# Two-layer model: average-pooling mixer, state-space mixer, MLPs and RMS norms

A Trainium2 kernel in raw Bass, and a series of changes to it. Each change is traced through the code, then its result is given.

The kernel keeps a 512-token residual in `h` as eight feature tiles and passes it through a pooling mixer, an MLP, a state-space mixer and a second MLP. SyncE streams weight units into the two slots of `raw`; ScalarE rounds them into `whi`, Pool writes the remainder into `wlo`, and TensorE forms each product with these weights from three matmuls in `three`. In the opening phase VectorE and ScalarE normalise the token-major copy `xn` chunk by chunk, and TensorE multiplies it by the banded matrices in `pools`, accumulating onto banks that zero matmuls have set up. Several early buffers (`xn`, `junk`, `pools`, `zeros`) share bytes with later ones such as `act_hi` and `act_lo`. Each engine runs its own instruction stream, and named semaphores counted with `then_inc` and `wait_ge` order every handover.

## The inputs

The reference program's inputs, by name, type and shape:

~~~text
x: float32 [1, 512, 1024]
norm_mix_g: float32 [2, 1024]
norm_mlp_g: float32 [2, 1024]
pool_w: float32 [1, 4, 256, 256]
pool_b: float32 [1, 1024]
pool_scale: float32 [1, 1024]
ssm_w_in: float32 [1, 1024, 5152]
ssm_conv_w: float32 [1, 4, 3072]
ssm_conv_b: float32 [1, 3072]
ssm_dt_bias: float32 [1, 32]
ssm_a_log: float32 [1, 32]
ssm_d: float32 [1, 32]
ssm_norm_g: float32 [1, 2048]
ssm_w_out: float32 [1, 2048, 1024]
mlp_w1: float32 [2, 1024, 4096]
mlp_w2: float32 [2, 4096, 1024]
final_g: float32 [1024]
~~~

## The kernel

This version passes the check below. Parts that the changes do not touch are left out, as marked.

~~~python
from contextlib import ExitStack
import concourse.bass as bass
from concourse import mybir
from concourse.alu_op_type import AluOpType as ALU
F32 = mybir.dt.float32
F32R = mybir.dt.float32r
BF16 = mybir.dt.bfloat16
ACT = mybir.ActivationFunctionType
P = 128
TOK = 512
D_MODEL = 1024
KD = D_MODEL // P
D_FF = 4096
WINDOWS = (2, 4, 8, 16)
REACH = 16
HEADS, HD, GROUPS, CHUNKS, CONV_K = 32, 64, 4, 4, 4
HPG = HEADS // GROUPS
GT = HPG * HD // P
D_INNER = HEADS * HD
CONVS = GT + 2
EPS = 1e-5
N_SOFT = 7
U_POOL = 0
U_MLP0 = 2
BLK = 16
U_SSM = U_MLP0 + 64
U_GROUP = U_SSM + 7
PER_GROUP = GT + CONVS
U_OUT = U_SSM + 1 + 4 * PER_GROUP
U_MLP1 = U_OUT + 16
UNITS = U_MLP1 + 64
A_MLP0 = 2
A_SSM = A_MLP0 + 48
A_OUT = A_SSM + 1 + 4 * PER_GROUP
A_MLP1 = A_OUT + 16
COLS = {}
_at = 0
for _name, _n in (("g0", 8), ("g1", 8), ("g2", 8), ("g3", 8), ("gf", 8), ("pool_b", 8),
                  ("pool_scale", 8), ("conv_w", 96), ("conv_b", 24), ("norm_g", 16), ("skip", 16),
                  ("dt_bias", 32), ("a_log", 32)):
    COLS[_name] = _at
    _at += _n
N_PARAMS = _at
CHUNK_AFTER = {2: 0, 4: 1, 6: 2, 8: 3}
CHUNK_AFTER_LAST = {2: 0, 4: 1, 5: 2, 6: 3}
SEGMENT_AT = {0: 0, 2: 1, 4: 2, 6: 3}
SEGMENT_AT_LAST = {0: 0, 2: 1, 4: 2, 5: 3}
T_GATE, T_SQ, T_STAT = 0, 1, 4
T_NORM, T_NORM_LAST = (6, 8), (6, 7)
def tok_after(last):
    return 0
def build(nc, xt, x_tok, pooling, weights, params, consts, out_t):
    ctx = ExitStack()
    with ctx:
        sem = lambda name: ctx.enter_context(nc.semaphore(name))
        at = [nc.sbuf_base + 63 & ~63]
        def sb(name, shape, dtype=F32, offset=None):
            size = 4
            for n in shape[1:]:
                size *= n
            where = at[0] if offset is None else offset
            if offset is None:
                at[0] += size + 31 & ~31
            t = nc.alloc_sbuf_tensor_at(name, shape, dtype, offset=where)
            return t, where
        h, _ = sb("residual", [P, KD, TOK])
        xhi, _ = sb("x_hi", [P, KD, TOK], F32R)
        xhi_f = xhi[:, :, :].bitcast(F32)
        xlo, o_xlo = sb("x_lo", [P, KD, TOK], F32R)
        hg, _ = sb("scaled_residual", [P, KD, TOK], F32, o_xlo)
        act_hi, o_hi = sb("act_hi", [P, BLK, TOK], F32R)
        act_hi_f = act_hi[:, :, :].bitcast(F32)
        act_lo, o_lo = sb("act_lo", [P, BLK, TOK], F32R)
        yx, _ = sb("y_accumulated", [P, BLK, TOK], F32, o_lo)
        zs, _ = sb("z_silu", [P, BLK, TOK], F32, o_hi)
        xact, _ = sb("x_conv", [P, GT, TOK], F32, o_hi + 12 * TOK * 4)
        xn, _ = sb("x_token", [P, CHUNKS, D_MODEL], F32, o_hi)
        junk, _ = sb("x_token_squares", [P, D_MODEL], F32, o_lo)
        pools, _ = sb("pooling_matrices", [P, len(WINDOWS), 2 * (P + REACH)], F32, o_lo + 4 * D_MODEL)
        zeros, _ = sb("zeros", [P, TOK], BF16, o_lo + 4 * D_MODEL + 8 * len(WINDOWS) * (P + REACH))
        raw, _ = sb("w_raw", [P, 2, 1024])
        whi, _ = sb("w_hi", [P, 2, 1024], F32R)
        whi_f = whi[:, :, :].bitcast(F32)
        wlo, _ = sb("w_lo", [P, 2, 1024], F32R)
        prm, _ = sb("params", [P, N_PARAMS])
        cst, _ = sb("constants", [P, 3 * P])
        ones, upper, ident = (cst[:, i * P:(i + 1) * P] for i in range(3))
        r_tok, _ = sb("rstd_token", [P, CHUNKS])
        bias, _ = sb("pool_bias", [P, KD])
        tmp, _ = sb("tmp", [P, 2, TOK])
        sq, o_sq = sb("squares", [P, GT, TOK])
        ssq, _ = sb("square_sum", [P, TOK])
        rstd, _ = sb("rstd", [P, TOK])
        pre, _ = sb("conv_in", [P, CONV_K - 1 + TOK])
        bf, _ = sb("b_feature", [P, TOK])
        cf, _ = sb("c_feature", [P, GROUPS, TOK])
        xdt, _ = sb("x_dt", [P, CHUNKS, TOK])
        bt, _ = sb("b_token", [P, CHUNKS, P])
        cbm, _ = sb("cb_masked", [P, CHUNKS, P])
        dec, _ = sb("x_dt_decayed", [P, 2, TOK])
        mbuf, _ = sb("m", [P, 2, HPG * P])
        e2, _ = sb("decay_in", [P, 2, GT, P])
        state, _ = sb("state", [P, TOK])
# ... lines 104 to 124 left out
        acs_dram = nc.dram_tensor("acs_scratch", [GROUPS, CHUNKS, HPG, P], F32).ap()
        eacs_dram = nc.dram_tensor("eacs_scratch", [GROUPS, CHUNKS, HPG, P], F32).ap()
        bank = [ctx.enter_context(nc.psum_tensor(f"bank{i}", [P, TOK], F32)) for i in range(8)]
        acc = bank[0:2]
        XT_BANK = (bank[2], bank[4], bank[5], bank[6])
        b_misc, b_yd, b_yo, b_st, b_stat = bank[3], bank[4], bank[5], bank[6], bank[7]
        x_landed = [sem(f"x_landed{m}") for m in range(KD)]
        xtok_landed = [sem(f"x_token_landed{c}") for c in range(CHUNKS)]
# ... lines 133 to 138 left out
        mix_ready = sem("mix_ready")
        bias_ready = sem("pool_bias_ready")
        biased = sem("x_biased")
        biased_pool = sem("x_biased_pool")
        params_landed = sem("params_landed")
        consts_landed = sem("consts_landed")
        raw_landed = [sem("raw_landed0"), sem("raw_landed1")]
# ... lines 146 to 206 left out
        out_written = sem("out_written")
        def col(name, i, n=1):
            return prm[:, bass.ds(COLS[name] + i, n)]
        prep_from = [None, None, (h_done, 8), (acc_drained, A_OUT + 8), (h_done, 24)]
        gains = ["g0", "g1", "g2", "g3", "gf"]
        sq_base = [None, 0, 8, 32, 40]
        add_base = [None, 1, 10, 31, 40]
        stat_of = [None, 0, 1, 6, 7]
        SSM_SQ, SSM_ADD, SSM_STAT = 16, 18, 2
        block = ctx.enter_context(nc.Block())
        @block.sync
        def _(sp):
            def load_weights(c, r=0):
                if c >= 2:
                    sp.wait_ge(lo_ready, 2 * (c - 1) + 2 * r)
                sp.dma_start(raw[:, c % 2, :], weights[bass.ds(c + r, 1), :, :].rearrange("a p n -> (a p) n")
                             ).then_inc(raw_landed[c % 2], 16)
            def load_acs(g, c):
                sp.dma_start(mbuf[:, c % 2, :],
                             acs_dram[bass.ds(g, 1), c, :, :].rearrange("g h t -> g (h t)")
                             .to_broadcast([P, HPG * P])).then_inc(m_landed[c % 2], 16)
            def load_exp_acs(g, c):
                heads = eacs_dram[bass.ds(g, 1), c, :, :].rearrange("g (i two) t -> g two i t", two=2)
                for half in range(2):
                    sp.dma_start(e2[64 * half:64 * half + 64, c % 2, :, :],
                                 heads[:, half, :, :].to_broadcast([64, GT, P])).then_inc(e_landed[c % 2], 16)
            for c in range(CHUNKS):
                sp.dma_start(xn[:, c, :], x_tok[c, :, :]).then_inc(xtok_landed[c], 16)
            load_weights(0)
            for m in range(KD):
                if m == 2:
                    load_weights(1)
                sp.dma_start(h[:, m, :], xt[m, :, :]).then_inc(x_landed[m], 16)
            sp.dma_start(cst[:, :], consts).then_inc(consts_landed, 16)
            with sp.Fori(0, (U_GROUP - 1) // 2 - 1) as i:
                load_weights(2, 2 * i)
                load_weights(3, 2 * i)
            load_weights(U_GROUP - 1)
            load_weights(U_GROUP)
            sp.wait_ge(acsf_ready, 1)
            sp.wait_ge(decays, 3)
            for g in range(GROUPS):
                for src, dst in ((acs_f, acs_dram), (eacs_f, eacs_dram)):
                    sp.dma_start(dst[g].rearrange("c h t -> h c t"),
                                 src[g * HPG:(g + 1) * HPG, :].rearrange("h (c t) -> h c t", c=CHUNKS)
                                 ).then_inc(scratch, 16)
            load_weights(U_GROUP + 1)
            load_weights(U_GROUP + 2)
            sp.wait_ge(scratch, 2 * GROUPS * 16)
            load_acs(0, 0)
            def group_loads(g, r, first=False, last=False):
                after = {c: t for t, c in (CHUNK_AFTER_LAST if last else CHUNK_AFTER).items()}
                for t in range(PER_GROUP):
                    load_weights(U_GROUP + 3 + t, r)
                    if t == 0:
                        if not first:
                            sp.wait_ge(yd_ready, 4 * g)
                        load_acs(g, 1)
                    if t == 1:
                        if not first:
                            sp.wait_ge(y_done, 4 * g)
                        load_exp_acs(g, 1)
                        load_exp_acs(g, 2)
                    for c in (2, 3):
                        if t == after[c - 2] + 1:
                            sp.wait_ge(yd_ready, 4 * g + c - 1)
                            load_acs(g, c)
                    if t == after[1] + 2:
                        sp.wait_ge(y_done, 4 * g + 2)
                        load_exp_acs(g, 3)
                    if not last and t == after[2] + 1:
                        sp.wait_ge(yd_ready, 4 * g + 3)
                        load_acs(g + 1, 0)
            group_loads(0, 0, first=True)
            with sp.Fori(1, GROUPS - 1) as g:
                group_loads(g, PER_GROUP * g)
            group_loads(GROUPS - 1, PER_GROUP * (GROUPS - 1), last=True)
            rest = U_GROUP + 3 + 4 * PER_GROUP
            with sp.Fori(0, (UNITS - rest) // 2) as i:
                load_weights(rest, 2 * i)
                load_weights(rest + 1, 2 * i)
            for u in range(rest + (UNITS - rest) // 2 * 2, UNITS):
                load_weights(u)
            for m in range(KD):
                sp.wait_ge(out_ready, m + 1)
                sp.dma_start(out_t[m, :, :], hg[:, m, :]).then_inc(out_written, 16)
            sp.wait_ge(out_written, 16 * KD)
        @block.scalar
        def _(act):
            act.dma_start(pools[:, :, :], pooling).then_inc(pools_landed, 16)
            act.dma_start(prm[:, :], params).then_inc(params_landed, 16)
            def round_half(c, half, r=0):
                if isinstance(r, int) and c + r >= UNITS:
                    return
                if half == 0:
                    act.wait_ge(raw_landed[c % 2], 16 * (c // 2 + 1) + 8 * r)
                if c >= 2:
                    act.wait_ge(wt_used, 2 * (c - 2) + half + 1 + 2 * r)
                part = slice(512 * half, 512 * half + 512)
                act.activation(whi[:, c % 2, part], raw[:, c % 2, part], ACT.Copy).then_inc(hi_ready, 1)
            def round_weights(c, r=0):
                round_half(c, 0, r)
                round_half(c, 1, r)
            def square(m, slot):
                act.activation(sq[:, slot, :], h[:, bass.ds(m, 1), :].rearrange("p a t -> p (a t)"),
                               ACT.Square).then_inc(sq_ready, 1)
            def prepare(n, m, slot, last=False):
                if slot is not None:
                    act.wait_ge(ssq_added, add_base[n] + m - 1)
                s, count = prep_from[n] if n > 1 else (acc_drained, 0) if m < 2 else (pool_added, -2)
                act.wait_ge(s, count + m + 1)
                if last and isinstance(m, int) and m == KD - 1:
                    square(m, slot)
                if last:
                    act.activation(hg[:, bass.ds(m, 1), :], h[:, bass.ds(m, 1), :], ACT.Copy,
                                   scale=col(gains[n], m)).then_inc(hg_ready, 1)
                else:
                    act.activation(xhi[:, bass.ds(m, 1), :], h[:, bass.ds(m, 1), :], ACT.Copy,
                                   scale=col(gains[n], m)).then_inc(xhi_ready, 1)
                if slot is not None and not (last and isinstance(m, int) and m == KD - 1):
                    square(m, slot)
            def root(k, buf=r_tok):
                act.wait_ge(stat_drained, k + 1)
                act.activation(buf[:, :], buf[:, :], ACT.Sqrt).then_inc(sqrt_done, 1)
            act.wait_ge(ssq_added, 1)
            act.activation(tmp[:, 0, 0:1], ssq[:, 0:1], ACT.Sqrt)
            for c in range(CHUNKS):
                act.wait_ge(xtok_landed[c], 16)
                act.activation(junk[:, :], xn[:, c, :], ACT.Square, accum_out=r_tok[:, c:c + 1]
                               ).then_inc(sum_ready, 1)
                act.wait_ge(tok_mean, c + 1)
                act.activation(r_tok[:, c:c + 1], r_tok[:, c:c + 1], ACT.Sqrt).then_inc(tok_root, 1)
            act.wait_ge(params_landed, 16)
            def pooled(m):
                act.wait_ge(mix_ready, m + 1)
                act.activation(xhi[:, m, :], bank[m][:, :], ACT.Copy, scale=col("g0", m)
                               ).then_inc(pooled_hi, 1)
            def add_bias(m):
                act.wait_ge(x_landed[m], 16)
                act.activation(h[:, m, :], h[:, m, :], ACT.Identity, bias=bias[:, m:m + 1]).then_inc(biased, 1)
            round_weights(0)
            for m in range(6):
                pooled(m)
            act.wait_ge(bias_ready, 1)
            add_bias(0)
            add_bias(1)
            round_weights(1)
            add_bias(2)
            add_bias(3)
            pooled(6)
            pooled(7)
            add_bias(4)
            prepare(1, 0, None)
            prepare(1, 1, None)
            round_half(2, 0)
            prepare(1, 2, None)
            prepare(1, 3, None)
            round_half(2, 1)
            for m in range(4, KD):
                prepare(1, m, None)
            round_weights(3)
            def mlp(u0, blk_base, n, n_next):
                for blk in range(2):
                    hid = blk_base + 16 * blk
                    with act.Fori(0, BLK // 2) as i:
                        for e in range(2):
                            round_weights(u0 + 32 * blk + e + 2, 2 * i)
                            if blk == 0 and e == 0:
                                act.wait_ge(ssq_added, add_base[n] + i)
                                square(i, 0)
                            act.wait_ge(hid_sq_ready, hid + e + 1 + 2 * i)
                            act.activation(act_hi[:, bass.ds(2 * i + e, 1), :], tmp[:, e:e + 1, :],
                                           ACT.Copy).then_inc(hid_hi_ready, 1)
                    def down(i, r):
                        for e in range(4):
                            round_weights(u0 + 32 * blk + BLK + e + 2, r)
                            if blk == 1 and e % 2:
                                prepare(n_next, 2 * i + e // 2, e // 2, n_next == 4)
# ... lines 385 to 388 left out
            def silu(dst, slot):
                act.activation(dst, tmp[:, slot:slot + 1, :], ACT.Silu).then_inc(silu_done, 1)
            def conv_silu(g, q):
# ... lines 392 to 395 left out
                if q >= 2:
                    act.wait_ge(silu_done, PER_GROUP * g + q + 1)
                    act.activation(yx[:, bass.ds(GT * g + q - 2, 1), :], xact[:, q - 2:q - 1, :], ACT.Copy,
                                   scale=col("skip", GT * g + q - 2)).then_inc(skip_ready, 1)
            round_weights(U_SSM + 2)
            root(1, rstd)
            act.activation(exp_a[:, :], col("a_log", 0, HEADS), ACT.Exp).then_inc(dt_exp, 1)
            round_weights(U_SSM + 3)
            act.wait_ge(dt_na, 1)
# ... lines 405 to 415 left out
            def exp_segments(g, c):
                act.wait_ge(seg_ready, 4 * g + c + 1)
                act.activation(mbuf[:, c % 2, :], mbuf[:, c % 2, :], ACT.Exp).then_inc(exp_done, 1)
            def group_squares(g):
                act.wait_ge(gated, g + 1)
                for i in range(GT):
                    act.activation(sq[:, i:i + 1, :], yx[:, bass.ds(GT * g + i, 1), :],
                                   ACT.Square).then_inc(sq_ready, 1)
            def group(g, r, first=False, last=False):
                sched = CHUNK_AFTER_LAST if last else CHUNK_AFTER
                segs = SEGMENT_AT_LAST if last else SEGMENT_AT
# ... lines 427 to 463 left out
        def _(pool):
            pool.memset(pre[:, 0:CONV_K - 1], 0.0).then_inc(pads_clear, 1)
            def split_half(c, half, r=0):
                if isinstance(r, int) and c + r >= UNITS:
                    return
                pool.wait_ge(hi_ready, 2 * c + half + 1 + 2 * r)
                part = slice(512 * half, 512 * half + 512)
                pool.tensor_tensor(wlo[:, c % 2, part], raw[:, c % 2, part], whi_f[:, c % 2, part],
                                   ALU.subtract).then_inc(lo_ready, 1)
            def split_weights(c, r=0):
                split_half(c, 0, r)
                split_half(c, 1, r)
            def clear_sum(n):
                if n > 1:
                    pool.wait_ge(stat_ready, stat_of[n])
                pool.memset(ssq[:, :], 0.0).then_inc(ssq_added, 1)
            def add_squares(n, m, slot):
                pool.wait_ge(sq_ready, sq_base[n] + m + 1)
                pool.wait_ge(ssq_added, add_base[n] + m)
                pool.tensor_tensor(ssq[:, :], ssq[:, :], sq[:, slot, :], ALU.add).then_inc(ssq_added, 1)
            clear_sum(1)
            split_weights(0)
            split_weights(1)
            pool.wait_ge(bias_ready, 1)
            for m in range(5, KD):
                pool.wait_ge(x_landed[m], 16)
                pool.tensor_tensor(h[:, m, :], h[:, m, :], bias[:, m:m + 1].to_broadcast([P, TOK]), ALU.add
                                   ).then_inc(biased_pool, 1)
            split_weights(2)
# ... lines 493 to 533 left out
            def y_residue(g, i):
                pool.wait_ge(yhi_ready, GT * g + i + 1)
                tile = bass.ds(GT * g + i, 1)
                pool.tensor_tensor(act_lo[:, tile, :], yx[:, tile, :], act_hi_f[:, tile, :],
                                   ALU.subtract).then_inc(ylo_ready, 1)
            def group(g, r, first=False, last=False):
                t_norm = T_NORM_LAST if last else T_NORM
                for t in range(PER_GROUP + (2 if last else 0)):
                    split_half(U_GROUP + 2 + t, 0, r)
# ... lines 543 to 573 left out
        def _(pe):
            def three(out, wh, wl, xh, xl, start, stop):
                pe.matmul(out, wh, xh, start=start, stop=False)
                pe.matmul(out, wh, xl, start=False, stop=False)
                return pe.matmul(out, wl, xh, start=False, stop=stop)
            def unit(c, r, out, hi, lo, tile0, start=True, stop=True, tile_wait=None, between=None):
                for k in range(8):
# ... lines 581 to 591 left out
            def accumulator(a, r=0):
                pe.wait_ge(acc_drained, a - 1 + r)
                return acc[a % 2][:, :]
            def statistic(tiles):
                pe.wait_ge(ssq_added, tiles)
                pe.matmul(b_stat[:, :], ones, ssq[:, :], start=True, stop=True).then_inc(stat_ready, 1)
            def statistic_by_token(tiles):
                pe.wait_ge(ssq_added, tiles)
                for c in range(CHUNKS):
                    last = pe.matmul(b_stat[:, c:c + 1], ssq[:, P * c:P * c + P], ones[:, 0:1],
                                     start=True, stop=True)
                last.then_inc(stat_ready, 1)
            def spread(n):
                pe.wait_ge(diag_ready, CHUNKS * (n + 1))
                pe.matmul(b_stat[:, :], ones, diag[:, :], start=True, stop=True).then_inc(spread_ready, 1)
            pe.wait_ge(zeros_ready, 1)
            for m in range(2 * KD):
                pe.matmul(bank[m % KD][:, :], zeros[:, 0:P], zeros[:, :], start=m < KD, stop=False)
            pe.wait_ge(pools_landed, 16)
            for c in range(CHUNKS):
                n = P if c == CHUNKS - 1 else P + REACH
                for m in range(KD):
                    if m % 4 == 0:
                        pe.wait_ge(xn_ready, 2 * c + m // 4 + 1)
                    o = 0 if c == 0 else P + REACH
                    last = pe.matmul(bank[m][:, P * c:P * c + n], xn[:, c, P * m:P * m + P],
                                     pools[:, m // 2, o:o + n], start=False, stop=c == CHUNKS - 1)
                    if c == CHUNKS - 1:
                        last.then_inc(mix_ready, 1)
            def pool_maps(gi):
                pe.wait_ge(lo_ready, gi + 1)
                pe.wait_ge(pooled_lo, 2 * gi + 2)
                for mt in range(2):
                    for k in range(2):
                        w = bass.ds(512 * (gi % 2) + 256 * mt + 128 * k, P)
                        last = three(bank[2 * gi + mt][:, :], whi[:, gi // 2, w], wlo[:, gi // 2, w],
                                     xhi[:, 2 * gi + k, :], xlo[:, 2 * gi + k, :], k == 0, k == 1)
                last.then_inc(wt_used, 1)
            for gi in range(4):
                pool_maps(gi)
            def mlp(u0, a0, x_base, hid_base, squares):
                for blk in range(2):
                    with pe.Fori(0, BLK // 2) as i:
                        for e in range(2):
                            out = accumulator(a0 + 24 * blk + e, 2 * i)
                            unit(u0 + 32 * blk + e, 2 * i, out, xhi, xlo, 0,
                                 tile_wait=(lambda k: pe.wait_ge(xlo_ready, x_base + k + 1)) if e == 0 else None)
                    if blk == 0:
                        statistic(squares)
                    base = hid_base + BLK * blk
# ... lines 642 to 665 left out
            for c in range(CHUNKS):
                last = pe.matmul(bank[2][0:HEADS, P * c:P * c + P], adt[:, c, :], upper, start=True, stop=True)
            last.then_inc(cum_ready, 1)
            for j in range(4, 7):
# ... lines 670 to 686 left out
            def c_chunk(g, c):
                return cf[:, bass.ds(g, 1), P * c:P * c + P].rearrange("p a t -> p (a t)")
            def chunk(g, c):
# ... lines 690 to 703 left out
                if c < CHUNKS - 1:
                    pe.wait_ge(dec_ready, 3 * g + c + 1)
                    pe.wait_ge(bt_ready, g + 1)
                    pe.matmul(b_st[:, :], bt[:, c, :], dec[:, c % 2, :], start=True, stop=True).then_inc(st_ready, 1)
            def group(g, r, first=False, last=False):
                sched = CHUNK_AFTER_LAST if last else CHUNK_AFTER
                segs = SEGMENT_AT_LAST if last else SEGMENT_AT
# ... lines 711 to 737 left out
            for c in range(CHUNKS):
                pe.matmul(bank[2 + c][:, 0:1], ssq[:, P * c:P * c + P], ones[:, 0:1], start=True, stop=False)
            pe.wait_ge(sq_ready, sq_base[4] + KD)
            for c in range(CHUNKS):
                last = pe.matmul(bank[2 + c][:, 0:1], sq[:, 1, P * c:P * c + P], ones[:, 0:1],
                                 start=False, stop=True)
            last.then_inc(stat_ready, 1)
            for c in range(CHUNKS):
# ... lines 746 to 749 left out
        def _(dve):
            steps = [0]
            def link(ins):
                steps[0] += 1
                ins.then_inc(chain, 1)
                dve.wait_ge(chain, steps[0])
            def residue(n, m):
                dve.wait_ge(xhi_ready, 8 * (n - 1) + m + 1)
                tile = bass.ds(m, 1)
                dve.scalar_tensor_tensor(out=xlo[:, tile, :], in0=h[:, tile, :], scalar=col(gains[n], m),
                                         in1=xhi_f[:, tile, :], op0=ALU.mult, op1=ALU.subtract
                                         ).then_inc(xlo_ready, 1)
            def mean(k, buf, n):
                dve.wait_ge(stat_ready, k + 1)
                dve.tensor_scalar(buf[:, :], b_stat[:, :], 1.0 / n, EPS, ALU.mult, ALU.add
                                  ).then_inc(stat_drained, 1)
            def invert(k, buf, roots):
                if roots is None:
                    dve.wait_ge(stat_drained, k + 1)
                else:
                    dve.wait_ge(sqrt_done, roots)
                dve.reciprocal(buf[:, :], buf[:, :]).then_inc(recip_done, 1)
            def diagonals(k, n, roots):
                dve.wait_ge(stat_ready, k + 1)
                dve.tensor_scalar(r_tok[:, :], b_stat[:, 0:CHUNKS], 1.0 / n, EPS, ALU.mult, ALU.add
                                  ).then_inc(stat_drained, 1)
                make_diagonals(roots)
            def make_diagonals(roots):
                dve.wait_ge(sqrt_done, roots)
                dve.reciprocal(r_tok[:, :], r_tok[:, :]).then_inc(inverted, 1)
                dve.wait_ge(inverted, roots - 1)
                for c in range(CHUNKS):
                    dve.tensor_scalar(diag[:, P * c:P * c + P], ident, r_tok[:, c:c + 1], None, ALU.mult
                                      ).then_inc(diag_ready, 1)
            dve.memset(zeros[:, :], 0.0).then_inc(zeros_ready, 1)
            for c in range(CHUNKS):
                r = r_tok[:, c:c + 1]
                dve.wait_ge(sum_ready, c + 1)
                dve.tensor_scalar(r, r, 1.0 / D_MODEL, EPS, ALU.mult, ALU.add).then_inc(tok_mean, 1)
                dve.wait_ge(tok_root, c + 1)
                link(dve.reciprocal(r, r))
                for half in range(2):
                    part = xn[:, c, 512 * half:512 * half + 512]
                    dve.tensor_scalar(part, part, r, None, ALU.mult).then_inc(xn_ready, 1)
                if c == 0:
                    dve.wait_ge(params_landed, 16)
                    dve.tensor_tensor(bias[:, :], col("pool_b", 0, KD), col("pool_scale", 0, KD), ALU.mult
                                      ).then_inc(bias_ready, 1)
            def pooled_residue(m):
                dve.wait_ge(pooled_hi, m + 1)
                dve.scalar_tensor_tensor(out=xlo[:, m, :], in0=bank[m][:, :], scalar=col("g0", m),
                                         in1=xhi_f[:, m, :], op0=ALU.mult, op1=ALU.subtract
                                         ).then_inc(pooled_lo, 1)
            def add_pooled(m):
                dve.wait_ge(wt_used, m // 2 + 1)
                if m < 5:
                    dve.wait_ge(biased, m + 1)
                else:
                    dve.wait_ge(biased_pool, m - 4)
                dve.scalar_tensor_tensor(out=h[:, m, :], in0=bank[m][:, :], scalar=col("pool_scale", m),
                                         in1=h[:, m, :], op0=ALU.mult, op1=ALU.add
                                         ).then_inc(acc_drained if m < 2 else pool_added, 1)
            for m in range(4):
                pooled_residue(m)
            for m in (0, 2):
                pooled_residue(m + 4)
                pooled_residue(m + 5)
                add_pooled(m)
                add_pooled(m + 1)
            for m in (4, 6):
                residue(1, m - 4)
# ... lines 821 to 825 left out
            def mlp(u0, a0, hid_base, k, n_next):
                for blk in range(2):
# ... lines 828 to 841 left out
                    if blk == 0:
                        mean(k, rstd, D_MODEL)
                        invert(k, rstd, None)
                        dve.wait_ge(recip_done, k + 1)
# ... lines 846 to 858 left out
            dve.wait_ge(wt_used, 2 * (U_SSM + 1))
            mean(1, rstd, D_MODEL)
            invert(1, rstd, 1)
            dve.wait_ge(recip_done, 2)
            dve.tensor_tensor(tmp[:, 0, :], acc[A_SSM % 2][:, :], rstd[:, :], ALU.mult).then_inc(acc_drained, 1)
            def conv_place(g, q):
                if isinstance(g, int) and g == 0:
                    return U_SSM + 1 + q, 0, q
                return U_GROUP + GT + q, PER_GROUP * (g - 1), CONVS * g + q
# ... lines 868 to 875 left out
            def conv_tap(g, q, k):
# ... lines 877 to 879 left out
                if k == CONV_K - 1:
# ... lines 881 to 883 left out
                    if j == 2:
                        dve.wait_ge(dtt_ready, 1)
                    dve.tensor_scalar(out, pre[:, CONV_K - 1:], col("conv_w", 24 * k + n),
                                      col("conv_b", n), ALU.mult, ALU.add).then_inc(conv_step, 1)
                else:
                    dve.wait_ge(conv_step, 3 * n + CONV_K - 1 - k)
                    dve.scalar_tensor_tensor(out=out, in0=pre[:, k:k + TOK], scalar=col("conv_w", 24 * k + n),
                                             in1=out, op0=ALU.mult, op1=ALU.add
                                             ).then_inc(conv_ready if k == 0 else conv_step, 1)
            def conv(g, q):
                conv_load(g, q)
                for k in range(CONV_K - 1, -1, -1):
                    conv_tap(g, q, k)
# ... lines 897 to 899 left out
            dve.wait_ge(dtt_ready, 1)
            dt_bias = col("dt_bias", 0, HEADS).unsqueeze(1).to_broadcast(hd4)
            dt_raw = b_misc[:, :].rearrange("p (c n) -> p c n", c=CHUNKS)[:, :, P - HEADS:]
            link(dve.tensor_tensor(dtx[:, :, :], dt_raw, dt_bias, ALU.add))
# ... lines 904 to 926 left out
            dve.tensor_tensor(dend[:, :], cum[:, 1, :], cum[:, 0, :], ALU.subtract).then_inc(dend_in, 1)
            dve.tensor_copy(acs_f[:, :], bank[2][0:HEADS, :]).then_inc(acsf_ready, 1)
            for q in range(3, CONVS):
                conv(0, q)
            heads3 = [P, HPG, HD]
            def by_head(ap):
                return ap.rearrange("p (h d) -> p h d", h=HPG)
            def of_group(t, c, g, n):
                return t[:, bass.ds(HEADS * c + HPG * g, HPG)].unsqueeze(2).to_broadcast([P, HPG, n])
            def y_chunk(g, c):
                return yx[:, bass.ds(GT * g, GT), P * c:P * c + P]
            def tiles(ap):
                return ap.rearrange("p (i t) -> p i t", i=GT)
            def segment_difference(g, c):
                dve.wait_ge(m_landed[c % 2], 16 * (c // 2 + 1) + 32 * g)
                m = by_head(mbuf[:, c % 2, :])
                dve.tensor_tensor(m, m, of_group(acs_t, c, g, P), ALU.subtract).then_inc(seg_step, 1)
            def segment_limit(g, c):
                dve.wait_ge(seg_step, 4 * g + c + 1)
                dve.tensor_scalar(mbuf[:, c % 2, :], mbuf[:, c % 2, :], 0.0, None, ALU.min).then_inc(seg_ready, 1)
            def decay_times_cb(g, c):
                dve.wait_ge(exp_done, 4 * g + c + 1)
                dve.wait_ge(cbm_ready, g + 1)
                m = by_head(mbuf[:, c % 2, :])
                dve.tensor_tensor(m, m, cbm[:, c:c + 1, :].to_broadcast([P, HPG, P]), ALU.mult
                                  ).then_inc(m_ready, 1)
            def y_diagonal(g, c):
                if c == 0:
                    dve.wait_ge(skip_ready, GT * g + GT)
                dve.wait_ge(yd_ready, 4 * g + c + 1)
                y = y_chunk(g, c)
                dve.tensor_tensor(y, y, tiles(b_yd[:, :]), ALU.add).then_inc(y_step if c else y_done, 1)
            def y_decay(g, c):
                dve.wait_ge(yo_ready, 3 * g + c)
                dve.wait_ge(e_landed[c % 2], 32 * (c // 2 + 1) + 64 * g if c % 2 else 32 + 32 * g)
                dve.tensor_tensor(tiles(ytmp[:, :]), tiles(b_yo[:, :]), e2[:, c % 2, :, :], ALU.mult
                                  ).then_inc(y_step, 1)
            def y_off(g, c):
                dve.wait_ge(y_step, 6 * g + 2 * c)
                y = y_chunk(g, c)
                dve.tensor_tensor(y, y, tiles(ytmp[:, :]), ALU.add).then_inc(y_done, 1)
            def state_decay(g, c):
                dve.wait_ge(state_ready, 3 * g + c)
                dve.tensor_tensor(by_head(state[:, :]), by_head(state[:, :]), of_group(cd, c, g, HD), ALU.mult
                                  ).then_inc(h_step, 1)
# ... lines 972 to 987 left out
            def gate(g):
                dve.wait_ge(y_done, 4 * g + 4)
                y = yx[:, bass.ds(GT * g, GT), :]
                dve.tensor_tensor(y, y, zs[:, bass.ds(GT * g, GT), :], ALU.mult).then_inc(gated, 1)
            def take_spread(g):
                dve.wait_ge(spread_ready, g + 1)
                dve.tensor_scalar(rg[:, :], b_stat[:, :], 1.0, None, ALU.mult).then_inc(recip_done, 1)
            def norm_y(g, i):
                dve.wait_ge(recip_done, SSM_STAT + g + 1)
                y = yx[:, bass.ds(GT * g + i, 1), :]
                dve.scalar_tensor_tensor(out=y, in0=y, scalar=col("norm_g", GT * g + i),
                                         in1=rg[:, :].unsqueeze(1), op0=ALU.mult, op1=ALU.mult
                                         ).then_inc(yn_ready, 1)
            def norm_hi(g, i):
                dve.wait_ge(yn_ready, GT * g + i + 1)
                tile = bass.ds(GT * g + i, 1)
                dve.tensor_scalar(act_hi[:, tile, :], yx[:, tile, :], 1.0, None, ALU.mult).then_inc(yhi_ready, 1)
            def zgate(g, r, t):
                a = A_SSM + 7 + t
                dve.wait_ge(wt_used, 2 * (U_GROUP + t + 1) + 2 * r)
                dve.wait_ge(silu_done, 7 + t - 2 + r)
                dve.tensor_tensor(tmp[:, (7 + t) % 2, :], acc[a % 2][:, :], rstd[:, :], ALU.mult
                                  ).then_inc(acc_drained, 1)
            def add_chunk(g, c):
# ... lines 1012 to 1018 left out
                if c < CHUNKS - 1:
                    state_add(g, c)
            def group(g, r, first=False, last=False):
                sched = CHUNK_AFTER_LAST if last else CHUNK_AFTER
                segs = SEGMENT_AT_LAST if last else SEGMENT_AT
                for t in range(PER_GROUP + (2 if last else 0)):
# ... lines 1025 to 1027 left out
                    if t < GT or last:
# ... lines 1029 to 1048 left out
                        if last and t == 6:
                            gate(g)
                        if last and t in T_NORM_LAST:
                            i = 0 if t == T_NORM_LAST[0] else 2
                            norm_y(g - 1, i)
                            norm_y(g - 1, i + 1)
# ... lines 1055 to 1065 left out
                    q, c = t - GT, sched.get(t - 1)
                    i = None if first else {T_NORM[0]: 0, T_NORM[1]: 2}.get(t)
                    if not first and t == T_STAT + 1:
                        take_spread(g - 1)
# ... lines 1070 to 1099 left out
            def add_output(n):
                a, m = A_OUT + n, n % KD
                dve.wait_ge(wt_used, 2 * (U_OUT + n + 1))
                dve.tensor_tensor(h[:, m, :], h[:, m, :], acc[a % 2][:, :], ALU.add).then_inc(acc_drained, 1)
# ... lines 1104 to 1112 left out
            for c in range(CHUNKS):
                last = dve.tensor_scalar(r_tok[:, c:c + 1], bank[2 + c][:, 0:1], 1.0 / D_MODEL, EPS,
                                         ALU.mult, ALU.add)
            last.then_inc(stat_drained, 1)
# ... lines 1117 to 1121 left out
def kernel(**inputs):
    import numpy as np
    import concourse.bacc as bacc
    from concourse.bass_utils import run_bass_kernel_spmd
    a = {k: np.asarray(v) for k, v in inputs.items()}
    def units(w, k_tiles=8):
        k, n = w.shape
        t = w.reshape(k // (P * k_tiles), k_tiles, P, n // P, P)
        return t.transpose(3, 0, 2, 1, 4).reshape(-1, P, k_tiles * P)
    def mlp(i):
        w1, w2 = a["mlp_w1"][i], a["mlp_w2"][i]
        parts = []
        for blk in range(2):
            cols = slice(blk * BLK * P, (blk + 1) * BLK * P)
            parts += [units(w1[:, cols]), units(w2[cols, :])]
        return parts
# ... lines 1138 to 1142 left out
    def conv_cols(g):
        return np.r_[b0 - x0 + g * P:b0 - x0 + (g + 1) * P, c0 - x0 + g * P:c0 - x0 + (g + 1) * P,
                     g * gw:(g + 1) * gw]
    ssm = [units(w_in[:, -P:]), units(w_in[:, x0 + conv_cols(0)])]
    for g in range(GROUPS):
        ssm.append(units(w_in[:, z0 + g * gw:z0 + (g + 1) * gw]))
        if g + 1 < GROUPS:
            ssm.append(units(w_in[:, x0 + conv_cols(g + 1)]))
    w_out = a["ssm_w_out"][0]
    out = [units(w_out[:1024]), units(w_out[1024:])]
    weights = np.concatenate([pool, *mlp(0), *ssm, *out, *mlp(1)])
    assert weights.shape[0] == UNITS
    def tiles(v):
        return v.reshape(-1, P).T
    channels = np.concatenate([conv_cols(g) for g in range(GROUPS)])
    rows = lambda v: np.broadcast_to(v, (P, v.shape[-1]))
    table = {
        "g0": tiles(a["norm_mix_g"][0]), "g1": tiles(a["norm_mlp_g"][0]),
        "g2": tiles(a["norm_mix_g"][1]), "g3": tiles(a["norm_mlp_g"][1]), "gf": tiles(a["final_g"]),
        "pool_b": tiles(a["pool_b"][0]), "pool_scale": tiles(a["pool_scale"][0]),
        "conv_w": np.concatenate([tiles(a["ssm_conv_w"][0][k][channels]) for k in range(CONV_K)], axis=1),
        "conv_b": tiles(a["ssm_conv_b"][0][channels]), "norm_g": tiles(a["ssm_norm_g"][0]),
        "skip": tiles(np.repeat(a["ssm_d"][0], HD)),
        "dt_bias": rows(a["ssm_dt_bias"][0]), "a_log": rows(a["ssm_a_log"][0]),
    }
    params = np.concatenate([table[k] for k in COLS], axis=1)
    consts = np.concatenate([np.ones((P, P)), np.triu(np.ones((P, P))), np.eye(P)], axis=1)
    s, l = np.arange(P)[:, None], np.arange(P)[None, :]
    mats = []
    for w in WINDOWS:
        near = (l >= s) & (l - s < w)
        first = near / np.minimum(l + 1, w) - (l == s)
        later = near / w - (l == s)
        before = ((l + P - s < w) / w)[:, :REACH]
        mats.append(np.concatenate([first, before, later, before], axis=1))
    pooling = np.stack(mats, axis=1)
    arrays = {"xt": a["x"][0].T.reshape(KD, P, TOK), "x_tok": a["x"][0].reshape(CHUNKS, P, D_MODEL),
              "pooling": pooling.astype(np.float32), "weights": weights, "params": params,
              "consts": consts.astype(np.float32)}
    arrays = {k: np.ascontiguousarray(v) for k, v in arrays.items()}
    nc = bacc.Bacc("TRN2", target_bir_lowering=False, num_devices=1)
    args = [nc.dram_tensor(k, list(v.shape), F32, kind="ExternalInput").ap() for k, v in arrays.items()]
    out_t = nc.dram_tensor("out_t", [KD, P, TOK], F32, kind="ExternalOutput").ap()
    build(nc, *args, out_t)
    r = run_bass_kernel_spmd(nc, [arrays], core_ids=[0])
    return np.ascontiguousarray(r.results[0]["out_t"].reshape(D_MODEL, TOK).T)[None]
~~~

## The check

Each version is built for the chip and then run in the instruction-level simulator with its race detector on. The run must end, and the outputs must be finite and agree with the reference within bounds. A version can fail by a data race (a PSUM bank conflict among them), a semaphore race, a deadlock, NaN or inf, wrong values, a read of memory that it has not written, or a refusal by the build. The simulator fills memory that was never written with NaN and refuses most reads of bytes that still belong to an earlier tile.

## Change 1, to the kernel above

~~~diff
--- before.py
+++ after.py
@@ -351,11 +351,10 @@
             add_bias(0)
             add_bias(1)
             round_weights(1)
-            add_bias(2)
-            add_bias(3)
             pooled(6)
             pooled(7)
-            add_bias(4)
+            for m in range(2, 5):
+                add_bias(m)
             prepare(1, 0, None)
             prepare(1, 1, None)
             round_half(2, 0)
@@ -613,9 +612,12 @@
                 for m in range(KD):
                     if m % 4 == 0:
                         pe.wait_ge(xn_ready, 2 * c + m // 4 + 1)
-                    o = 0 if c == 0 else P + REACH
-                    last = pe.matmul(bank[m][:, P * c:P * c + n], xn[:, c, P * m:P * m + P],
-                                     pools[:, m // 2, o:o + n], start=False, stop=c == CHUNKS - 1)
+                    x_tile, o = xn[:, c, P * m:P * m + P], 0
+                    if c == 0:
+                        o = REACH
+                        pe.matmul(bank[m][:, 0:o], x_tile, pools[:, m // 2, 0:o], start=False, stop=False)
+                    last = pe.matmul(bank[m][:, P * c + o:P * c + n], x_tile,
+                                     pools[:, m // 2, REACH + o:REACH + n], start=False, stop=c == CHUNKS - 1)
                     if c == CHUNKS - 1:
                         last.then_inc(mix_ready, 1)
             def pool_maps(gi):
~~~

The change issues `add_bias(2)` to `add_bias(4)` after `pooled(7)`, splits chunk 0's pooling matmul at column `REACH`, and reads `pools` from new offsets. Two things are to be checked: whether `pooled(6)` and `pooled(7)` can finish before `biased` passes 2, and whether the columns of `pools` read at `0:o` and from `REACH + o` hold the blocks that `mats` places there for each chunk.

`pooled(6)` waits for `mix_ready` 7 and `pooled(7)` for 8. TensorE raises those counts in chunk 3, after `pools_landed` and `xn_ready` 8, and none of these needs `biased`. The added matmul carries no increment, so `mix_ready` still ends at 8. On VectorE `add_pooled(1)` precedes `pooled_residue(6)` and needs `biased` 2, which `add_bias(0)` and `add_bias(1)` supply earlier in ScalarE's queue. The reordering holds.

`mats` still appends `[first, before, later, before]`, so a window's 288 columns hold `first` at 0:128, `before` at 128:144, `later` at 144:272 and `before` at 272:288. Chunk 0 reads 0:16 correctly, then 32:160 for bank columns 16:144, so bank column 16 receives `first` column 32. Chunks 1 and 2 read 16:160 and chunk 3 reads 16:144, where `later` does not begin until 144.

Apart from chunk 0's first 16 tokens, token `128c + j` with j below 112 therefore gets from chunk c the weights of `first` column j + 16, a window 16 tokens too far on. Every read is in bounds and ordered, yet all eight banks hold wrong sums, which `pooled`, `pool_maps` and `add_pooled` carry into `h`.

Verdict: it gives wrong values.

Result: the version gave wrong values.

~~~text
output 0 (1, 512, 1024): relative error 6.624e-01 (under 2e-2 is asked for); farthest at (0, 266, 615): -2.5975260734558105 for 1.295470118522644
~~~

## Change 2, to the kernel above

~~~diff
--- before.py
+++ after.py
@@ -351,11 +351,10 @@
             add_bias(0)
             add_bias(1)
             round_weights(1)
-            add_bias(2)
-            add_bias(3)
             pooled(6)
             pooled(7)
-            add_bias(4)
+            for m in range(2, 5):
+                add_bias(m)
             prepare(1, 0, None)
             prepare(1, 1, None)
             round_half(2, 0)
@@ -791,10 +790,9 @@
                 for half in range(2):
                     part = xn[:, c, 512 * half:512 * half + 512]
                     dve.tensor_scalar(part, part, r, None, ALU.mult).then_inc(xn_ready, 1)
-                if c == 0:
-                    dve.wait_ge(params_landed, 16)
-                    dve.tensor_tensor(bias[:, :], col("pool_b", 0, KD), col("pool_scale", 0, KD), ALU.mult
-                                      ).then_inc(bias_ready, 1)
+            dve.wait_ge(params_landed, 16)
+            dve.tensor_tensor(bias[:, :], col("pool_b", 0, KD), col("pool_scale", 0, KD), ALU.mult
+                              ).then_inc(bias_ready, 1)
             def pooled_residue(m):
                 dve.wait_ge(pooled_hi, m + 1)
                 dve.scalar_tensor_tensor(out=xlo[:, m, :], in0=bank[m][:, :], scalar=col("g0", m),
~~~

The change issues `add_bias(2)` to `add_bias(4)` after `pooled(7)`, and computes `bias` after VectorE's loop over the token chunks instead of within its first pass. Two things are to be checked: whether no step that VectorE's loop waits for itself depends on `bias_ready`, and whether `pooled(6)` and `pooled(7)` can finish without `biased` passing 2.

In each pass VectorE waits for `sum_ready`, `tok_root` and its own `chain`. ScalarE raises the first two in its chunk loop, which needs `ssq_added` 1 from `clear_sum(1)`, `xtok_landed[c]` and VectorE's `tok_mean`. ScalarE waits for `bias_ready` after `pooled(5)`, and Pool after `split_weights(1)`, so neither wait stands in front of the loop's sources. The loop ends with `xn_ready` at 8. `params_landed` comes from a transfer that ScalarE issues before its first wait, so `bias` is then written. The moved wait still precedes `pooled_residue`, which reads `col("g0", m)`, and both readers of `bias` still wait for `bias_ready`.

`pooled(6)` and `pooled(7)` need `mix_ready` 7 and 8, raised by TensorE after `xn_ready` 8. VectorE reaches `pooled_residue(6)` after `add_pooled(0)` and `add_pooled(1)`, which need `wt_used` 1 and `biased` 1 and 2; `add_bias(0)` and `add_bias(1)` stay ahead of `pooled(6)`. The new loop then raises `biased` to 3, 4 and 5 in tile order, which `add_pooled(2)`, `add_pooled(3)` and `add_pooled(4)` wait for.

Verdict: it passes the check.

Result: the version passed the check.

## Change 3, on top of change 2

~~~diff
--- before.py
+++ after.py
@@ -76,8 +76,8 @@
         xact, _ = sb("x_conv", [P, GT, TOK], F32, o_hi + 12 * TOK * 4)
         xn, _ = sb("x_token", [P, CHUNKS, D_MODEL], F32, o_hi)
         junk, _ = sb("x_token_squares", [P, D_MODEL], F32, o_lo)
-        pools, _ = sb("pooling_matrices", [P, len(WINDOWS), 2 * (P + REACH)], F32, o_lo + 4 * D_MODEL)
-        zeros, _ = sb("zeros", [P, TOK], BF16, o_lo + 4 * D_MODEL + 8 * len(WINDOWS) * (P + REACH))
+        pools, _ = sb("pooling_matrices", [P, len(WINDOWS), P + 2 * REACH], F32, o_lo + 4 * D_MODEL)
+        zeros, _ = sb("zeros", [P, TOK], BF16, o_lo + 4 * D_MODEL + 4 * len(WINDOWS) * (P + 2 * REACH))
         raw, _ = sb("w_raw", [P, 2, 1024])
         whi, _ = sb("w_hi", [P, 2, 1024], F32R)
         whi_f = whi[:, :, :].bitcast(F32)
@@ -232,6 +232,7 @@
                                  heads[:, half, :, :].to_broadcast([64, GT, P])).then_inc(e_landed[c % 2], 16)
             for c in range(CHUNKS):
                 sp.dma_start(xn[:, c, :], x_tok[c, :, :]).then_inc(xtok_landed[c], 16)
+            sp.dma_start(prm[:, :], params).then_inc(params_landed, 16)
             load_weights(0)
             for m in range(KD):
                 if m == 2:
@@ -294,7 +295,6 @@
         @block.scalar
         def _(act):
             act.dma_start(pools[:, :, :], pooling).then_inc(pools_landed, 16)
-            act.dma_start(prm[:, :], params).then_inc(params_landed, 16)
             def round_half(c, half, r=0):
                 if isinstance(r, int) and c + r >= UNITS:
                     return
@@ -612,9 +612,12 @@
                 for m in range(KD):
                     if m % 4 == 0:
                         pe.wait_ge(xn_ready, 2 * c + m // 4 + 1)
-                    o = 0 if c == 0 else P + REACH
-                    last = pe.matmul(bank[m][:, P * c:P * c + n], xn[:, c, P * m:P * m + P],
-                                     pools[:, m // 2, o:o + n], start=False, stop=c == CHUNKS - 1)
+                    x_tile, o = xn[:, c, P * m:P * m + P], 0
+                    if c == 0:
+                        o = REACH
+                        pe.matmul(bank[m][:, 0:o], x_tile, pools[:, m // 2, 0:o], start=False, stop=False)
+                    last = pe.matmul(bank[m][:, P * c + o:P * c + n], x_tile,
+                                     pools[:, m // 2, REACH + o:REACH + n], start=False, stop=c == CHUNKS - 1)
                     if c == CHUNKS - 1:
                         last.then_inc(mix_ready, 1)
             def pool_maps(gi):
@@ -1172,7 +1175,7 @@
         first = near / np.minimum(l + 1, w) - (l == s)
         later = near / w - (l == s)
         before = ((l + P - s < w) / w)[:, :REACH]
-        mats.append(np.concatenate([first, before, later, before], axis=1))
+        mats.append(np.concatenate([first[:, :REACH], later, before], axis=1))
     pooling = np.stack(mats, axis=1)
     arrays = {"xt": a["x"][0].T.reshape(KD, P, TOK), "x_tok": a["x"][0].reshape(CHUNKS, P, D_MODEL),
               "pooling": pooling.astype(np.float32), "weights": weights, "params": params,
~~~

The change shrinks `pools` to `P + 2 * REACH` columns with `zeros` placed accordingly, splits chunk 0's pooling matmul at column `REACH`, and loads `prm` from the sync queue. Two things are to be checked: whether `first` and `later` agree from column `REACH` on for every window, with the read offsets matching `mats`, and whether `params_landed` reaches 16 without depending on any reader of `prm`.

`first` divides by `np.minimum(l + 1, w)`, which equals w once l is at least w - 1. The largest window is 16, so from column 16 on `first` and `later` agree for all four. `mats` now holds `first` 0:16 at 0:16, `later` at 16:144 and `before` at 144:160. Chunk 0 reads 0:16, then 32:160, which is `later` 16:128 and `before`, into bank columns 16:144. Chunks 1 and 2 read 16:160 and chunk 3 reads 16:144, so each gets its own blocks. The two pieces of chunk 0 cover 0:144 once, onto columns that the zero matmuls wrote, and `mix_ready` still counts 8.

The host array is `[128, 4, 160]`, the shape of `pools`. From `o_lo`, `junk` takes bytes 0 to 4096, `pools` to 6656 and `zeros` to 7680, without overlap.

On SyncE the transfer into `prm` follows four `x_tok` loads, and no wait stands before it. It alone adds 16 to `params_landed` in place of ScalarE's transfer. ScalarE waits for 16 before `pooled`, and VectorE before writing `bias`, so no reader of `prm` gates it.

Verdict: it passes the check.

Result: the version passed the check.

## Change 4, to the kernel above

~~~diff
--- before.py
+++ after.py
@@ -294,7 +294,6 @@
         @block.scalar
         def _(act):
             act.dma_start(pools[:, :, :], pooling).then_inc(pools_landed, 16)
-            act.dma_start(prm[:, :], params).then_inc(params_landed, 16)
             def round_half(c, half, r=0):
                 if isinstance(r, int) and c + r >= UNITS:
                     return
@@ -351,11 +350,10 @@
             add_bias(0)
             add_bias(1)
             round_weights(1)
-            add_bias(2)
-            add_bias(3)
             pooled(6)
             pooled(7)
-            add_bias(4)
+            for m in range(2, 5):
+                add_bias(m)
             prepare(1, 0, None)
             prepare(1, 1, None)
             round_half(2, 0)
~~~

The change takes the `dma_start` of `params` into `prm` out of the scalar queue, and issues `add_bias(2)` to `add_bias(4)` after `pooled(7)`. Two things are to be checked: whether `pooled(6)` and `pooled(7)` can finish without `biased` passing 2, and whether a transfer in the program fills `prm` and brings `params_landed` to the 16 that ScalarE and VectorE wait for.

`pooled(6)` and `pooled(7)` wait for `mix_ready` 7 and 8, which TensorE raises in chunk 3 after `xn_ready` 8. `add_bias(0)` and `add_bias(1)` stay ahead of them and give the `biased` 2 that `add_pooled(1)` needs before `pooled_residue(6)`, so the reordering closes no circle.

VectorE's first pass scales chunk 0, bringing `xn_ready` to 2, and at `c == 0` executes `dve.wait_ge(params_landed, 16)`. The deleted line wrote `prm` and raised that semaphore. With it gone, the instructions each queue can issue before it stops include no such transfer, and `params_landed` stays at 0.

VectorE therefore never raises `tok_mean` to 2, and ScalarE, having squared chunk 1, stops at `act.wait_ge(tok_mean, c + 1)` with c = 1. It never reaches `round_weights(0)`, so `hi_ready` stays at 0 and Pool stops in `split_weights(0)` on a wait for 1. SyncE's `load_weights(2)` needs `lo_ready` 2 from Pool. TensorE finishes chunk 0 and waits for `xn_ready` 3 against 2. All five queues are stopped, and none can raise `params_landed`.

Verdict: it deadlocks.

Result: the version deadlocked.

~~~text
DeadlockException: Deadlock detected!
simulate(): machine quiescent with 63 timeline(s) still parked — deadlock:
  core 0 I-1804: parked on SemWait { wait: SyncWait { sync_type: semaphore, id: 126, ant_name: Some("w_hi_ready"), wait_mode: sem_ge_imm, wait_value: Some(1), wait_reg: None }, receive_overhead_ns: 35 }
  core 0 I-1806: parked on DeviceAcquire { device: Engine { engine: Pool, component: WAIT_STAGE }, role: OTHER, parts: DeviceParts { mask: 65535, mode: 0 } }
  core 0 I-1808: parked on DeviceAcquire { device: Engine { engine: Pool, component: WAIT_STAGE }, role: OTHER, parts: DeviceParts { mask: 65535, mode: 0 } }
  core 0 I-1810: parked on DeviceAcquire { device: Engine { engine: Pool, component: WAIT_STAGE }, role: OTHER, parts: DeviceParts { mask: 65535, mode: 0 } }
[cut]
~~~
